# A change to a kernel

A Trainium2 kernel in Tile. Each change is traced through the code before it is run; then its result is given, and at the end why.

## The inputs

From the reference program:

~~~python
D_MODEL = 1024
BATCH = 1
SEQ = 256
DEPTH = 2
N_MIXERS = 2
N_A_LAYERS = (DEPTH + N_MIXERS - 1) // N_MIXERS
N_B_LAYERS = DEPTH // N_MIXERS
D_FF = 4 * D_MODEL
RMS_EPS = 1e-6
ROPE_THETA = 10000.0
N_MOD = 6
D_RNN = 1280
LRU_BLOCKS = 5
LRU_BLOCK = D_RNN // LRU_BLOCKS
CONV_WIDTH = 4
LRU_C = 8.0
N_HEADS = 16
HEAD_DIM = D_MODEL // N_HEADS
KV_DIM = HEAD_DIM
IDX_HEADS = 8
IDX_DIM = 64
TOPK_MAX = 256
Q_BLOCK = 128
B_WIDTHS = (N_HEADS * HEAD_DIM, KV_DIM, KV_DIM, IDX_HEADS * IDX_DIM, IDX_DIM, IDX_HEADS)
B_IN = sum(B_WIDTHS)
B_SPLITS = tuple(int(v) for v in np.cumsum(B_WIDTHS)[:-1])
GRID_W = 64
NA_HEADS = 8
NA_HEAD_DIM = 64
NA_WIN_ROWS = 8
NA_WIN_COLS = 16
NA_WIDTH = NA_HEADS * NA_HEAD_DIM
MLA_HEADS = 8
MLA_Q_RANK = 384
MLA_KV_RANK = 256
MLA_NOPE_DIM = 64
MLA_ROPE_DIM = 32
MLA_V_DIM = 64
MLA_WIDTH = MLA_HEADS * MLA_V_DIM
ROPE_BASE = 10000.0
N_EXPERTS = 16
EC_CAPACITY = 2
EXPERT_FF = 1024
PLE_DIM = 256
IN_COLS = sum(IN_SPLITS)
def setup_inputs(seed=0):
    out = dict(first_inputs(seed))
    for name, value in second_inputs(seed + 1).items():
        if name != "x":
            out[name + "_2"] = value
    return out
def setup_inputs(seed=0):
    import zlib
    import numpy as np
    out = dict(_drawn_inputs(seed))
    spreads = {}
    factors = {'norm_mix_g': 2.783,
     'norm_ffn_g': 2.921,
     'a_conv_b': 3.345,
     'a_gate_r_b': 8.0,
     'a_gate_i_b': 7.833,
     'b_q_norm_g': 8.0,
     'b_k_norm_g': 8.0,
     'norm_mix_2': 7.951,
     'na_rpb_2': 8.0,
     'mla_q_norm_2': 8.0,
     'mla_kv_norm_2': 8.0,
     'norm_moe_2': 7.766,
     'norm_ple_2': 8.0,
     'norm_final_2': 5.653}
    for name, (base, spread) in spreads.items():
        noise = np.random.default_rng([zlib.crc32(name.encode()), seed]).standard_normal(out[name].shape)
        drawn = base * np.exp(spread * noise) if base else spread * noise
        out[name] = __import__('jax').numpy.asarray(drawn.astype(out[name].dtype))
    for name, factor in factors.items():
        out[name] = (out[name] * factor).astype(out[name].dtype)
    return out
~~~

## The kernel

This version passes the check below. Parts that the changes do not touch are left out, as marked.

~~~python
from contextlib import ExitStack
import numpy as np
import concourse.bass as bass
import concourse.tile as tile
from concourse import mybir
from concourse._compat import with_exitstack
F32 = mybir.dt.float32
F32R = mybir.dt.float32r
AF = mybir.ActivationFunctionType
ALU = mybir.AluOpType
AX = mybir.AxisListType
PSUM = bass.MemoryType.PSUM
D = 1024
T = 256
NT = 2
# ... lines 16 to 35 left out
for _n, _w in (("ident", 128), ("iota", 32), ("mla_c", 64), ("mla_s", 64),
# ... lines 37 to 41 left out
def _constants():
# ... lines 43 to 46 left out
    put("ident", np.eye(128, dtype=np.float32))
# ... lines 48 to 124 left out
class Stream:
    def __init__(self, nc, slots, plan):
        self.nc, self.plan, self.free, self.own = nc, plan, list(slots), list(slots)
        self.at = 0
        self.where = {}
        self.want = 0
        self.held = []
        self.back = []
        self.pump()
    def pump(self):
        while self.free and self.at < len(self.plan):
            key, parts = self.plan[self.at]
            slot = self.free.pop(0)
            for view, src in parts:
                DMAK[self.nc.sync.dma_start(out=view(slot), in_=src).ins.name] = key
# ... lines 140 to 144 left out
        slot = self.where.pop(key)
        if any(slot is b for b in self.back):
            self.back = [b for b in self.back if b is not slot]
        elif self.want and any(slot is b for b in self.own):
# ... lines 149 to 157 left out
        out, self.held = self.held[:n], self.held[n:]
# ... lines 159 to 162 left out
    def give(self, slots):
        self.free += slots
        self.pump()
def V3(k, n, off=0):
    return lambda s: s[:, off:off + k * n].rearrange("p (k n) -> p k n", n=n)
def rows(src, k0, k):
    return src[k0 * 128:(k0 + k) * 128, :].rearrange("(k p) n -> p k n", p=128)
@with_exitstack
def body(ctx: ExitStack, tc, A, out, dbg=None):
    nc = tc.nc
    ve, sc, gp, pe = nc.vector, nc.scalar, nc.gpsimd, nc.tensor
    ctx.enter_context(tc.manual_schedule())
    fix = ctx.enter_context(tc.tile_pool(name="fix", bufs=1))
# ... lines 176 to 178 left out
    bankA = [psp.tile([128, 512], F32, name=f"psA{i}") for i in range(4)]
    bankW = [psp.tile([128, 512], F32, name=f"psW{i}") for i in range(4)]
    xt = fix.tile([128, NK, T], F32, name="xt")
    class Parts:
        def __init__(self, halves, part):
            self.halves, self.part = halves, part
        def __getitem__(self, at):
# ... lines 186 to 189 left out
            return self.halves[first // 4][p, slice(o, o + n) if isinstance(c, slice) else o, t]
    def tiles(name, dt, which=None):
        n, shape = {"act": (2, [128, NK, T + 2]), "act2": (2, [128, 8, T]), "spl": (LOOK + 1, [128, 2, SLOT // 2])}[name]
        ts = [fix.tile(shape, dt, name=f"{name}{i}") for i in (which or range(n))]
        if dt == F32:
            return [t.rearrange("p k n -> p (k n)")[:, 0:SLOT] for t in ts]
        return [Parts(ts, i) for i in range(2)] if name == "act2" else ts
    act, act2 = tiles("act", F32R), tiles("act2", F32R)
    misc = fix.tile([128, 5136], F32, name="misc")
# ... lines 199 to 211 left out
    spl = tiles("spl", F32R)
# ... lines 213 to 216 left out
        def matmul(self, *a, **k):
            r = _mm(*a, **k)
            counted["n"] = r.ins.name
            return r
        def transpose(self, *a, **k):
            r = _tr(*a, **k)
            counted["n"] = r.ins.name
            return r
    pe = PEC()
    MARKS.clear()
    def mark(nm):
        MARKS.append((nm, counted["n"]))
# ... lines 229 to 233 left out
    def psA():
        b = bankA.pop(0)
        bankA.append(b)
        return b
# ... lines 238 to 250 left out
    ident = C("ident")
# ... lines 252 to 254 left out
    def load_cols(key, src, c0, n):
        load(key, (V3(NK, n), src[:, c0:c0 + n].rearrange("(k p) n -> p k n", p=128)))
    def load_rows(key, src, k0, k):
        load(key, (V3(k, src.shape[1]), rows(src, k0, k)))
# ... lines 259 to 267 left out
    def load_k512(key, src, c0):
        for i in range(2):
            load(key + (i,), (V3(4, 512), src[512 * i:512 * i + 512, c0:c0 + 512].rearrange("(k p) n -> p k n", p=128)))
    def load_ffn(l, side=lambda j: None):
        for j in range(16):
            load_cols(("f1", l, j), A["ffn_w1"][l], 256 * j, 256)
# ... lines 274 to 286 left out
    def load_in(n, half):
        load_cols(("ain", n, half), A["a_w_in"][n], 256 * half, 256)
# ... lines 289 to 306 left out
    def ada_beside(j):
        for g, n0, n1 in ADA_AT:
            for k in range(NK):
                if j == (ada_step(n0, n1, 4 * k) if k < NBESIDE else n1) // 2 - 1:
                    load_ada_k(1, g, k)
    def ada_step(n0, n1, j):
        return n0 + j * (n1 - n0) // (4 * NBESIDE)
    load_ffn(0, ada_beside)
    for k in range(4):
        load_ada_k(1, 2, k)
    load_k512(("bin", 1), A["b_w_in"], 200)
    load_ada_k(1, 2, 4)
    load_cols(("bin", 0), A["b_w_in"], 0, 200)
    for i in range(2):
        load_k512(("bin", 2 + i), A["b_w_in"], 200 + 512 * (1 + i))
        load_ada_k(1, 2, 5 + i)
    load_ada_k(1, 2, 7)
    for i in range(4):
        load_rows(("bout", i), A["b_w_out"], 2 * i, 2)
    load_ffn(1)
    for l in range(2):
        w = A["w_in_2"][l]
        for k in range(2):
            load_cols(("naqk", l, k, 0), w, 512 * k, 256)
        load_k512(("nav", l), w, 1024)
        for k in range(2):
            load_cols(("naqk", l, k, 1), w, 512 * k + 256, 256)
        for i, n in enumerate((256, 256, 160)):
            load_cols(("lat", l, i), w, 1536 + 256 * i, n)
# ... lines 336 to 344 stand in the diff
        for i in range(4):
            load_rows(("wout", l, i), A["w_out_2"][l], 2 * i, 2)
        for e in range(16):
            if e == 12:
                load_rows(("plew", l), A["ple_w_2"][l], 0, 2)
            for nm in ("1", "3", "2"):
                for i in range(4):
                    load_rows(("moe" + nm, l, e, i), A[f"moe_w{nm}_2"][l, e], 2 * i, 2)
        for i in range(4):
            load_rows(("pleg", l, i), A["ple_gate_w_2"][l], 2 * i, 2)
    sc.dma_start(out=col, in_=A["cols"])
    sc.dma_start(out=con, in_=A["consts"][:, 0:NKEPT])
    gp.dma_start(out=xt, in_=A["xT"])
    st = Stream(nc, ring, plan)
    pieces = []
    def piece(key, view, last):
        pieces.append((key, view, last))
    def piece_cols(key, f, n, last, w=128):
        piece(key, lambda s: V3(NK, n)(s)[:, :, f * 128:f * 128 + w], last)
    def piece_row(key, i, last):
        piece(key, lambda s: s[:, i * 1024:i * 1024 + 1024].rearrange("p (k n) -> p k n", k=1), last)
    def pieces_cols(key):
        for f in range(2):
            piece_cols(key, f, 256, f == 1)
    def pieces_rows(key):
        for i in range(2):
            piece_row(key, i, i == 1)
    def pieces_k512(key):
        for i in range(2):
# ... lines 374 to 385 left out
    for what, n, *half in lru:
        if what == "in":
            pieces_cols(("ain", n, half[0]))
        elif what == "ri":
            pieces_gates(n)
        elif what == "out":
            pieces_rows(("aout", n))
    pieces_ffn(0)
    pieces_k512(("bin", 1))
    for i in range(4):
        piece(("bin", 0), lambda s, i=i: V3(NK, 200)(s)[:, 2 * i:2 * i + 2, :], i == 3)
    for i in range(2):
        pieces_k512(("bin", 2 + i))
    for i in range(4):
        pieces_rows(("bout", i))
    pieces_ffn(1)
    for l in range(2):
        def pieces_qk(j):
            for k in range(2):
                piece_cols(("naqk", l, k, j // 2), j % 2, 256, j % 2 == 1)
        pieces_qk(0)
        pieces_k512(("nav", l))
        for j in range(1, 4):
            pieces_qk(j)
        for i in range(2):
            pieces_cols(("lat", l, i))
        piece_cols(("lat", l, 2), 0, 160, False)
        piece_cols(("lat", l, 2), 1, 160, True, 32)
        for i, nf in enumerate((2, 1)):
            for f in range(nf):
# ... lines 416 to 424 stand in the diff
        for i in range(4):
            pieces_rows(("wout", l, i))
        barriers.add(len(pieces))
        for i in range(4):
            pieces_rows(("pleg", l, i))
    ready, buf_of, pinned = {}, {}, []
    low_by = {"eng": ve}
    pos = {"split": 0, "use": 0}
    def split_next():
        i = pos["split"]
        key, view, last = pieces[i]
        src = view(st.get(key))
        k, n = src.shape[1], src.shape[2]
        buf = spl.pop(0)
        spl.append(buf)
        h, lw = (buf[:, i, 0:k * n].rearrange("p (k n) -> p k n", n=n) for i in range(2))
        sc.activation(out=h, in_=src, func=AF.Copy)
        low_by["eng"].tensor_tensor(out=lw, in0=src, in1=h.bitcast(F32), op=ALU.subtract)
        if last:
            st.done(key)
        ready[i] = (h, lw)
        buf_of[i] = buf
        pos["split"] += 1
    def use_piece(key, lag=0, pin=False):
        i = pos["use"]
        assert pieces[i][0] == key, (pieces[i][0], key)
        while pos["split"] <= i:
            split_next()
        while pos["split"] < len(pieces) and pos["split"] < i + len(spl) - lag and pieces[pos["split"]][0] in st.where:
# ... lines 454 to 465 left out
    def look_ahead(n=LOOK + 1):
        i = pos["use"]
        while pos["split"] < len(pieces) and pos["split"] < i + n and pieces[pos["split"]][0] in st.where:
            split_next()
    def mm3(ps, s_hi, s_lo, m_hi, m_lo, first, last):
        pe.matmul(ps, s_hi, m_hi, start=first, stop=False)
        pe.matmul(ps, s_lo, m_hi, start=False, stop=False)
        pe.matmul(ps, s_hi, m_lo, start=False, stop=last)
    def ws(ps, key, rhs, c0=0, pc=None):
# ... lines 475 to 479 left out
    def wm(banks, key, lhs, k0, ktot, kl=None, pc=None):
# ... lines 481 to 483 left out
        for i in range(kk):
            k = k0 + i
            for tt in range(NT):
                xh = lhs[0][:, kl + i, tt * 128:tt * 128 + 128]
                xl = lhs[1][:, kl + i, tt * 128:tt * 128 + 128]
                for n, b in enumerate(banks[tt]):
# ... lines 490 to 492 left out
    def ws_multi(outs, keys, rhs, behind):
        pcs = [use_piece(k, i) for i, k in enumerate(keys)]
# ... lines 495 to 529 left out
    def last_rows(banks, keys, ms, stages, beside=None):
        pcs = [use_piece(k, i) for i, k in enumerate(keys)]
        def mm(p):
            for c in (2 * p, 2 * p + 1):
                for i, pc in enumerate(pcs):
# ... lines 535 to 551 left out
        sc.activation(out=t, in_=flatc(pair(xt, p)), func=AF.Square)
# ... lines 553 to 575 left out
    def stat():
        nst["ps"] = ps = psA() if nst.get("in_a") else psW()
        for tt in range(NT):
# ... lines 579 to 581 left out
        ve.tensor_scalar(out=v, in0=nst["ps"][:, 0:2], scalar1=1.0 / D, scalar2=EPS, op0=ALU.mult, op1=ALU.add)
        gp.tensor_tensor(out=rr, in0=v, in1=mhalf[:, 0:2], op=ALU.pow)
    def row_of_r():
        ps = nst["ps"]
        for tt in range(NT):
            pe.matmul(ps[:, 128 + 128 * tt:256 + 128 * tt], rr[:, tt:tt + 1].broadcast_to([128, 128]), ident,
                      start=True, stop=True)
        sc.activation(out=rb, in_=ps[:, 128:384], func=AF.Copy)
    def hi_of(dst, a):
        def f(p):
            for c in (2 * p, 2 * p + 1):
                sc.activation(out=dst[0][:, c, 0:T], in_=xt[:, c, :], func=AF.Copy, scale=a[:, c:c + 1])
        return f
    def lo_of(dst, a):
        def f(p):
            for c in (2 * p, 2 * p + 1):
                ve.scalar_tensor_tensor(out=dst[1][:, c, 0:T], in0=xt[:, c, :], scalar=a[:, c:c + 1],
                                        in1=dst[0][:, c, 0:T].bitcast(F32), op0=ALU.mult, op1=ALU.subtract)
        return f
    def raw(add, dst, a):
        hi, lo = hi_of(dst, a), lo_of(dst, a)
        def s0(p):
# ... lines 604 to 608 left out
        def s1(p):
# ... lines 610 to 612 left out
        return [s0, s1]
# ... lines 614 to 617 left out
    def shift_col(dst, b):
        h, lw = (d[:, :, T:T + 2] for d in dst)
        b2 = b.unsqueeze(2).broadcast_to([128, NK, 2])
        sc.activation(out=h, in_=b2, func=AF.Copy)
        ve.tensor_tensor(out=lw, in0=b2, in1=h.bitcast(F32), op=ALU.subtract)
    low = misc[:, 0:2048]
# ... lines 624 to 626 left out
    def normed(dst, a, b, pre):
        for p in range(4):
            pre(p)
            t = tmp()
            for u in range(2):
                c = 2 * p + u
                sc.activation(out=dst[0][:, c, 0:T], in_=z[:, c, :], func=AF.Identity, scale=a[:, c:c + 1], bias=b[:, c:c + 1])
                ve.tensor_scalar(out=t[:, T * u:T * u + T], in0=z[:, c, :], scalar1=a[:, c:c + 1], scalar2=b[:, c:c + 1],
                                 op0=ALU.mult, op1=ALU.add)
            ve.tensor_tensor(out=pair(dst[1], p), in0=t.rearrange("p (c t) -> p c t", t=T),
                             in1=pair(dst[0], p).bitcast(F32), op=ALU.subtract)
# ... lines 638 to 643 left out
    def split_to(hi, lo, ps, a=None):
        if a is None:
            sc.activation(out=hi, in_=ps, func=AF.Copy)
            ve.tensor_tensor(out=lo, in0=ps, in1=hi.bitcast(F32), op=ALU.subtract)
            return
        sc.activation(out=hi, in_=ps, func=AF.Copy, scale=a)
# ... lines 650 to 655 left out
    sc.activation(out=sig, in_=cond, func=AF.Sigmoid)
# ... lines 657 to 662 left out
    def ada_k(ps, l, g, k):
        w = st.get(("ada", l, g, k))
# ... lines 665 to 667 left out
        st.done(("ada", l, g, k))
# ... lines 669 to 674 left out
    def ada_fin(l, g, ps, t=None):
        if t is None:
            t = tmp()
            sc.activation(out=t, in_=ps, func=AF.Copy)
        pt = psW()
        for j in range(4):
            pe.transpose(pt[:, j * 128:j * 128 + 128], t[:, j * 128:j * 128 + 128], ident)
        ada_bias(l, g, pt.rearrange("p (j v q i) -> p v q j i", v=2, q=2, i=32)[:, :, :, :, 0])
    def ada_mm(l, g):
        ps = psW()
# ... lines 685 to 687 left out
    def ada_beside(acc, l, g, k, i):
        w = st.get(("ada", l, g, k))
# ... lines 690 to 695 left out
        elif k == 0:
            sc.activation(out=acc[:, sl], in_=w[:, sl], func=AF.Copy, scale=c)
        else:
            t = early[:, sl]
            sc.activation(out=t, in_=w[:, sl], func=AF.Copy, scale=c)
            gp.tensor_tensor(out=acc[:, sl], in0=acc[:, sl], in1=t, op=ALU.add)
        if i == 3:
            st.done(("ada", l, g, k))
    def ada_sum(acc, l, g):
        ps = keep_bank()
# ... lines 706 to 712 left out
        sc.activation(out=t, in_=ps, func=AF.Copy)
# ... lines 714 to 720 left out
    def ffn(l, side, stages):
# ... lines 722 to 724 left out
        banks = [psA() for _ in range(4)]
# ... lines 726 to 732 left out
        def f2(m, pc):
            for c in range(NK):
                wrow(banks, pc, c, [a[:, m % 8, :] for a in act2], False)
# ... lines 736 to 738 left out
        for n in range(32):
            ps = ps2 if n == 2 else f1(n)
            t = tmp()
            r, s = t[:, 0:T], t[:, T:2 * T]
            b = small(1)
            ve.tensor_tensor(out=r, in0=ps[:, 0:T], in1=rb, op=ALU.mult)
            ve.tensor_copy(b, ps[:, T:T + 1])
            side(n, 0)
            pc = use_piece(("f2", l, (n - 3) // 2)) if n >= 3 else None
            sc.activation(out=r, in_=r, func=AF.Relu, bias=b)
            slot = n % 8
            sc.activation(out=act2[0][:, slot, :], in_=r, func=AF.Square)
            side(n, 1)
            ve.tensor_tensor(out=s, in0=r, in1=r, op=ALU.mult)
            ve.tensor_tensor(out=act2[1][:, slot, :], in0=s, in1=act2[0][:, slot, :].bitcast(F32), op=ALU.subtract)
            if n >= 3:
                f2(n - 3, pc)
        f2(29, use_piece(("f2", l, 14)))
        last_rows(banks, [("f2", l, 15)] * 2, [[a[:, c, :] for a in act2] for c in (6, 7)],
                  stages(add_g(banks, modv(l, 5))), {4: lambda: look_ahead(3)})
    def second(l):
        s0, s1, s2, s3, s4 = st.take(5)
        if l == 0:
            st.give([low, early])
        na_z = misc[:, 2048:5120].rearrange("p (h e) -> p h e", h=8)
        gp.dma_start(out=misc[:, 2048:5120], in_=A["na_z"][l])
        wr = wrt[:, l, :].rearrange("p (k e) -> p k e", e=16)
        gm = VC("norm_moe_2", 8 * l, 8)
        naq_t = s0[:, 0:1024].rearrange("p (c t) -> p c t", t=T)
        nak_t = s0[:, 1024:2048].rearrange("p (c t) -> p c t", t=T)
        na_v = s1[:, 0:1024].rearrange("p (t d) -> p t d", t=NT)
# ... lines 770 to 777 stand in the diff
        krope = sml[:, 128:192].rearrange("p (t n) -> p t n", t=NT)
        mx = sml[:, 192:208].rearrange("p (h t) -> p h t", t=NT)
        rsum = sml[:, 208:224].rearrange("p (t h) -> p t h", t=NT)
        def evac_qk(ps, j, k):
            if k:
                ve.tensor_tensor(out=nak_t[:, j, :], in0=ps[:, 0:256], in1=rb, op=ALU.mult)
            else:
                ve.scalar_tensor_tensor(out=naq_t[:, j, :], in0=ps[:, 0:256], scalar=0.125, in1=rb,
                                        op0=ALU.mult, op1=ALU.mult)
        def f_qk(j, k, between=None):
            ps = psW()
            ws(ps[:, 0:256], ("naqk", l, k, j // 2), act)
            if between:
                between()
            evac_qk(ps, j, k)
        prob = {}
        na_pt = [s4[:, 512 * i:512 * i + 512] for i in range(4)]
        ml_pt = [x[:, o:o + 512] for x, o in ((misc, 4096), (misc, 4608), (s1, 0), (s1, 512))]
        def norm_p(h):
            t = prob[h].rearrange("p (t s) -> p t s", t=NT)
            ri = small(2)
            ve.reciprocal(ri, rsum[:, :, h])
            gp.tensor_tensor(out=t, in0=t, in1=ri.unsqueeze(2).broadcast_to([128, NT, 256]), op=ALU.mult)
        def na_s(h):
            o = 64 * (h % 2)
            ps = psA()
            for tt in range(NT):
                pe.matmul(ps[:, tt * 256:tt * 256 + 256], naq_t[o:o + 64, h // 2, tt * 128:tt * 128 + 128],
                          nak_t[o:o + 64, h // 2, :], start=True, stop=True)
            t = tmp()
            for tt in range(NT):
                sl = slice(256 * tt, 256 * tt + 256)
                e = 128 if tt == 0 else 0
                ve.tensor_tensor_reduce(out=t[:, sl], in0=ps[:, sl], in1=na_z[:, h, e:e + 256], scale=1.0,
                                        scalar=-3.0e38, op0=ALU.add, op1=ALU.max, accum_out=mx[:, h, tt:tt + 1])
            ve.tensor_scalar(out=mx[:, h, :], in0=mx[:, h, :], scalar1=-1.0, scalar2=None, op0=ALU.mult)
            for tt in range(NT):
                sl = slice(256 * tt, 256 * tt + 256)
                sc.activation(out=t[:, sl], in_=t[:, sl], func=AF.Exp, bias=mx[:, h, tt:tt + 1],
                              accum_out=rsum[:, tt, h:h + 1])
            prob[h] = t
            norm_p(h)
# ... lines 820 to 827 stand in the diff
            for tt in range(NT):
                sl = slice(256 * tt, 256 * tt + 256)
                sc.activation(out=t[:, sl], in_=ps[:, sl], func=AF.Exp, scale=96.0 ** -0.5, bias=mx[:, h, tt:tt + 1],
                              accum_out=rsum[:, tt, h:h + 1])
            prob[h] = t
            norm_p(h)
        def att_t(h, pts):
            t = prob.pop(h)
            ps = psW()
            for kc in range(2):
                for tt in range(NT):
                    pe.transpose(ps[:, kc * 256 + tt * 128:kc * 256 + tt * 128 + 128],
                                 t[:, tt * 256 + kc * 128:tt * 256 + kc * 128 + 128], ident)
            pt = pts[h % 4]
            if h % 2:
                ve.tensor_copy(pt, ps)
            else:
                sc.activation(out=pt, in_=ps, func=AF.Copy)
        def att_pv(j, val, pts, c):
            po = psW()
            for kc in range(2):
                for u in range(2):
                    h = 2 * j + u
                    pe.matmul(po[64 * u:64 * u + 64, 0:256], val(kc, h), pts[h % 4][:, kc * 256:kc * 256 + 256],
                              start=kc == 0, stop=kc == 1, tile_position=(0, 64 * u))
            split_to(act2[0][:, c, :], act2[1][:, c, :], po[:, 0:256])
        va = [[psA()], [psA()]]
        prob["va"] = va
        def f_nav(i):
            wm(va, ("nav", l, i // 2), act, 2 * i, 8)
        def v_evac():
            for tt in range(NT):
                sc.activation(out=na_v[:, tt, :], in_=va[tt][0], func=AF.Copy, scale=rr[:, tt:tt + 1])
        ssq = {}
        def f_lat(j):
# ... lines 863 to 865 left out
            split_to(act2[0][:, j, :], act2[1][:, j, :], ps[:, 0:256], g)
            t = s3[:, 256 * j:256 * j + 256]
# ... lines 868 to 871 left out
        def f_ss():
            ps = psW()
            for i, j in enumerate((2, 4)):
# ... lines 875 to 880 left out
            for i, n in enumerate((384, 256)):
# ... lines 882 to 887 left out
        def f_krope():
# ... lines 889 to 894 left out
            sc.activation(out=t[0:32, 0:256], in_=pk[0:32, 0:256], func=AF.Copy)
            ps = psW()
            for tt in range(NT):
                pe.transpose(ps[:, 32 * tt:32 * tt + 32], t[0:32, 128 * tt:128 * tt + 128], ident[0:32, 0:32])
# ... lines 899 to 902 left out
        def rope2(dst, src, tt, H, eng):
# ... lines 904 to 908 left out
            eng.tensor_tensor(out=t1, in0=src, in1=bc(mc[:, tt]), op=ALU.mult)
            for a in range(4):
                b = a ^ 1
                eng.tensor_tensor(out=t2[:, :, 8 * a:8 * a + 8], in0=src[:, :, 8 * b:8 * b + 8],
                                  in1=bc(ms[:, tt, 8 * a:8 * a + 8]), op=ALU.mult)
            eng.tensor_tensor(out=dst, in0=t1, in1=t2, op=ALU.add)
        def f_kpe():
            for tt in range(NT):
                kr = krope[:, tt, :].unsqueeze(1)
                rope2(kr, kr, tt, 1, gp)
                ve.tensor_copy(k_n[:, tt, :, 64:96], krope[:, tt, :].unsqueeze(1).broadcast_to([128, 8, 32]))
        qn_f = q_n.rearrange("p t h e -> p t (h e)")
        def up(ps, pc, c0, n, k):
            for tt in range(NT):
                for i in range(k):
                    lh = act2[0][:, c0 + i, tt * 128:tt * 128 + 128]
                    ll = act2[1][:, c0 + i, tt * 128:tt * 128 + 128]
                    mm3(ps[tt], lh, ll, pc[0][:, i, :], pc[1][:, i, :], i == 0, i == k - 1)
        def f_wq(f):
            ps = psW()
            up([ps[:, 0:256], ps[:, 256:512]], use_piece(("wq", l, f // 2)), 0, 256, 3)
            for tt in range(NT):
                sc.activation(out=qn_f[:, tt, 256 * f:256 * f + 256], in_=ps[:, 256 * tt:256 * tt + 256],
                              func=AF.Copy, scale=rsq[:, tt:tt + 1])
        def f_wkv(f):
            ps = [psW(), psW()]
            up(ps, use_piece(("wkv", l)), 3, 512, 2)
            for tt in range(NT):
                v = ps[tt].rearrange("p (h e) -> p h e", e=128)
                sc.activation(out=k_n[:, tt, 4 * f:4 * f + 4, 0:64], in_=v[:, :, 0:64], func=AF.Copy,
                              scale=rsq[:, 2 + tt:3 + tt])
                ve.tensor_scalar(out=ml_v[:, tt, 4 * f:4 * f + 4, :], in0=v[:, :, 64:128],
                                 scalar1=rsq[:, 2 + tt:3 + tt], scalar2=None, op0=ALU.mult)
        def f_rope_q():
# ... lines 943 to 961 stand in the diff
                             in1=rb.unsqueeze(1).broadcast_to([128, 2, T]), op=ALU.mult)
            sc.activation(out=d, in_=d, func=AF.Tanh, scale=0.5)
        class Pick:
            def __init__(self, part, order):
                self.part, self.order = part, order
# ... lines 967 to 973 stand in the diff
            pc = use_piece((nm, l, f // 2))
            ps = psW()
            for u in range(2):
                ws(ps[:, 256 * u:256 * u + 256], None, src, c0=128 * u, pc=pc)
            gf = g[:, 2 * f:2 * f + 2, :].rearrange("p c t -> p (c t)")
            ve.scalar_tensor_tensor(out=gf, in0=gf, scalar=1.0, in1=ps, op0=ALU.add, op1=ALU.mult)
            if nm == "mlao":
                af = ga[:, 2 * f:2 * f + 2, :].rearrange("p c t -> p (c t)")
                ve.tensor_tensor(out=gf, in0=gf, in1=af, op=ALU.add)
                g3 = g[:, 2 * f:2 * f + 2, :]
                sc.activation(out=pair(act[0], f), in_=g3, func=AF.Copy)
                ve.tensor_tensor(out=pair(act[1], f), in0=g3, in1=pair(act[0], f).bitcast(F32), op=ALU.subtract)
        def na_t(h):
            att_t(h, na_pt)
        def ml_t(h):
            att_t(h, ml_pt)
        def na_pv(j):
            att_pv(j, lambda kc, h: na_v[:, kc, 64 * h:64 * h + 64], na_pt, oa_at[j])
        def ml_pv(j):
            att_pv(j, lambda kc, h: ml_v[:, kc, h, :], ml_pt, ob_at[j])
        mark('na')
        ps = [psW(), psW()]
        pcs = [use_piece(("naqk", l, k, 0), k, True) for k in range(2)]
        for i in range(4):
            for k in (2 * i, 2 * i + 1):
                for j in range(2):
                    mm3(ps[j][:, 0:256], pcs[j][0][:, k, :], pcs[j][1][:, k, :], act[0][:, k, 0:T], act[1][:, k, 0:T],
                        k == 0, k == 7)
            if i == 3:
# ... lines 1003 to 1011 left out
        for k in range(2):
            evac_qk(ps[k], 0, k)
        f_qk(1, 1)
        v_evac()
        na_s(0)
        f_qk(2, 0)
        na_s(1)
        f_qk(2, 1)
        na_t(0)
        na_s(2)
        f_qk(3, 0)
        na_t(1)
        na_s(3)
        f_qk(3, 1)
        for h in range(1, 4):
            if h % 2:
                na_pv(h // 2)
            na_t(h + 1)
            na_s(h + 3)
            f_lat(h - 1)
        na_t(5)
        na_s(7)
        f_lat(3)
        na_pv(2)
        na_t(6)
        f_lat(4)
        mark('lat')
        f_krope()
        na_t(7)
        f_ss()
# ... lines 1042 to 1093 stand in the diff
            wrows(banks, ("wout", l, k // 2), [a[:, k, 0:T] for a in act])
        lps = psW()
        open_group(lps[:, 0:32])
        def add_o(p):
            x_ = flatc(pair(xt, p))
            ve.scalar_tensor_tensor(out=x_, in0=banks[p], scalar=0.5, in1=x_, op0=ALU.mult, op1=ALU.add)
            square_late(p)
        def logits(p):
            for k in (2 * p, 2 * p + 1):
                for tt in range(NT):
                    pe.matmul(lps[:, 16 * tt:16 * tt + 16], xt[:, k, tt * 128:tt * 128 + 128], wr[:, k, :],
                              start=False, stop=k == 7 and tt == 1)
                if k in (4, 6):
                    stat_late(p)
        last_rows(banks, [("wout", l, 3)] * 2, [[a[:, c, 0:T] for a in act] for c in (6, 7)], [add_o, logits])
        rstd()
        plain = tiles("act", F32)
        more = tiles("spl", F32)
        st.give(more)
        extra += more
        dump(4 + 3 * l)
        mark('router')
        lg = small(32).rearrange("p (t e) -> p t e", t=NT)
        nm_ = small(2)
        rs = small(2)
        aff = sml[:, 384:416].rearrange("p (t e) -> p t e", t=NT)
        psv = lps[:, 0:32].rearrange("p (t e) -> p t e", t=NT)
        ve.tensor_reduce(out=nm_, in_=psv, axis=AX.X, op=ALU.max)
        ve.scalar_tensor_tensor(out=nm_, in0=nm_, scalar=-1.0, in1=rr, op0=ALU.mult, op1=ALU.mult)
        for tt in range(NT):
# ... lines 1124 to 1127 left out
        ps = psW()
        for tt in range(NT):
            pe.transpose(ps[0:16, tt * 128:tt * 128 + 128], aff[:, tt, :], ident)
        xn = plain[0][:, 0:2048].rearrange("p (t d) -> p t d", t=NT)
        for tt in range(NT):
            for n in range(2):
                px = psA()
                for c in range(4):
                    pe.transpose(px[:, 128 * c:128 * c + 128], xt[:, 4 * n + c, 128 * tt:128 * tt + 128], ident)
                sc.activation(out=xn[:, tt, 512 * n:512 * n + 512], in_=px, func=AF.Copy, scale=rr[:, tt:tt + 1])
        extra.append(flatc(xt))
        st.give(extra[-1:])
# ... lines 1140 to 1142 left out
        src = ps[0:16, 0:256]
        for _ in range(4):
            ve.max(out=mx8[0:16], in_=src)
            ve.match_replace(out=af_t, in_to_replace=mx8[0:16], in_values=src, imm_value=-1.0)
            src = af_t
# ... lines 1148 to 1152 left out
        ps = psW()
        for tt in range(NT):
            pe.transpose(ps[:, 16 * tt:16 * tt + 16], sl_[:, tt * 128:tt * 128 + 128], ident[0:16, 0:16])
        slot = small(32).rearrange("p (t e) -> p t e", t=NT)
# ... lines 1157 to 1164 left out
        o4 = misc[:, 4096:5120]
# ... lines 1166 to 1176 left out
        def scatter_mat(g):
# ... lines 1178 to 1184 left out
            for tt in range(NT):
                pe.transpose(ps[:, 128 * tt:128 * tt + 128], t[:, 128 * tt:128 * tt + 128], ident)
# ... lines 1187 to 1193 left out
        for e in range(16):
            mark(f'e{e}')
            g, el = e // 4, e % 4
            if e == 15:
# ... lines 1198 to 1200 left out
                for tt in range(NT):
                    sl = slice(128 * tt, 128 * tt + 128)
                    ve.tensor_scalar(out=dg[:, sl], in0=ident, scalar1=rms[:, tt:tt + 1], scalar2=None, op0=ALU.mult)
            ph = psW()
            for j, nm in enumerate(("1", "3")):
                for i in range(4):
                    key = ("moe" + nm, l, e, i)
                    w = V3(2, 1024)(st.get(key))
# ... lines 1209 to 1213 left out
                    st.done(key)
# ... lines 1215 to 1227 left out
            for j in range(2):
                pe.transpose(ps[:, 128 * j:128 * j + 128], hs[:, 256 + 128 * j:384 + 128 * j], ident)
            ht = tmp()
            sc.activation(out=ht[:, 0:256], in_=ps[:, 0:256], func=AF.Copy)
            po = psW()
            for i in range(4):
                key = ("moe2", l, e, i)
                w = V3(2, 1024)(st.get(key))
# ... lines 1236 to 1241 left out
                st.done(key)
                if e == 15:
                    add_x(4 + i)
            for q in range(4):
                if q % 2:
                    ve.tensor_copy(o4[32 * el:32 * el + 32, 256 * q:256 * q + 256], po[32 * q:32 * q + 32, 0:256])
                else:
                    sc.activation(out=o4[32 * el:32 * el + 32, 256 * q:256 * q + 256], in_=po[32 * q:32 * q + 32, 0:256],
                                  func=AF.Copy)
            if e == 12:
                st.hold(2)
            if e == 13:
                st.reclaim(extra + [low] * l)
            if e == 14 and l == 0:
                st.hold(3)
            if el == 3:
                if g == 0:
                    banks = [psA() for _ in range(4)]
# ... lines 1260 to 1263 left out
                if e == 15:
                    act[:], act2[:], spl[:] = tiles("act", F32R), tiles("act2", F32R), tiles("spl", F32R)
# ... lines 1266 to 1268 left out
                    def ple_in(p):
                        for c in (2 * p, 2 * p + 1):
                            sc.activation(out=act[0][:, c, 0:T], in_=chunk(banks, c), func=AF.Copy, scale=gple[:, c:c + 1])
# ... lines 1272 to 1278 left out
            if e == 13:
                hold = st.take(2)
# ... lines 1281 to 1283 left out
                w = V3(2, 1024)(st.get(("plew", l)))
                for p in range(4):
# ... lines 1286 to 1291 left out
                    sc.activation(out=flatc(pair(pw, p)), in_=ps, func=AF.Copy, scale=0.5)
                st.done(("plew", l))
# ... lines 1294 to 1315 left out
        else:
            nf = VC("norm_final")
            po = [[psA(), psA()], [psA(), psA()]]
            fx = misc[:, 0:2048].rearrange("p (c t) -> p c t", t=T)
# ... lines 1320 to 1324 left out
            def fin_c(p):
                if p >= 2:
                    stat_late(p)
                for c in (2 * p, 2 * p + 1):
                    for tt in range(NT):
                        pe.transpose(po[tt][c // 4][:, 128 * (c % 4):128 * (c % 4) + 128],
                                     fx[:, c, 128 * tt:128 * tt + 128], ident)
# ... lines 1332 to 1334 left out
            ot = misc[:, 2048:4096].rearrange("p (t d) -> p t d", t=NT)
            for n in range(2):
                for tt in range(NT):
# ... lines 1338 to 1340 left out
                    else:
                        sc.activation(out=o_, in_=po[tt][n], func=AF.Copy, scale=r)
                    nc.sync.dma_start(out=out[tt * 128:tt * 128 + 128, 512 * n:512 * n + 512], in_=o_)
        nst["in_a"] = False
        if l == 0:
            st.held += hold
        else:
            st.give(hold)
# ... lines 1349 to 1357 left out
    sc.activation(out=tb_, in_=tb_, func=AF.Exp)
# ... lines 1359 to 1374 left out
    st.hold(4)
# ... lines 1376 to 1393 left out
    held = st.take(4)
# ... lines 1395 to 1401 left out
    bx = Chunks(0, [misc[:, 0:2048], misc[:, 2048:3072]])
    bg, br_, bi_ = Chunks(0, held), Chunks(10, held), Chunks(20, held)
    xbp = [misc[:, 4096 + 520 * i:4616 + 520 * i].rearrange("p (c t) -> p c t", t=T + 4) for i in range(2)]
# ... lines 1405 to 1407 left out
    banks = [psA() for _ in range(4)]
    open_banks(banks)
    hT2 = [[a[:, 2 * i:2 * i + 2, :] for a in act2] for i in range(4)]
# ... lines 1411 to 1413 left out
    def lru_g1(n):
# ... lines 1415 to 1417 left out
        sc.activation(out=gbf, in_=pss["g"], func=AF.Copy)
        sc.activation(out=t, in_=gbf, func=AF.Square)
# ... lines 1420 to 1424 left out
        sc.activation(out=z, in_=z, func=AF.Tanh, scale=float(np.sqrt(2.0 / np.pi)))
        ve.scalar_tensor_tensor(out=gbf, in0=z, scalar=1.0, in1=gbf, op0=ALU.add, op1=ALU.mult)
    def lru_ri(n, g):
        pc = use_piece(("ag", n))
        ps = psW()
        for f in range(2):
            ws(ps[:, f * 256:f * 256 + 256], None, hT2[n % 2], c0=f * 128, pc=pc)
        dst = br_ if g == 0 else bi_
        for f in range(2):
            c = 2 * n + f
            sc.activation(out=dst(c)[:, 0, :], in_=ps[:, f * 256:f * 256 + 256], func=AF.Tanh, scale=0.5,
# ... lines 1436 to 1450 left out
        sc.activation(out=r_, in_=r_, func=AF.Sqrt)
# ... lines 1452 to 1460 left out
    def lru_y(n):
        y = hT2[2 + n % 2]
        sc.activation(out=y[0], in_=bg(2 * n, 2), func=AF.Copy, scale=0.25)
# ... lines 1464 to 1469 left out
    def lru_evac(n):
        if n == 0:
            for f in range(2):
                sc.activation(out=xbp[0][:, f, 4:4 + T], in_=two[f][:, 0:T], func=AF.Copy)
            return
        sc.activation(out=xbp[n % 2][:, :, 4:4 + T], in_=pss[0].rearrange("p (c t) -> p c t", t=T), func=AF.Copy)
# ... lines 1476 to 1491 left out
    def lru_xc(n):
        h = hT2[n % 2]
        sc.activation(out=h[0], in_=bx(2 * n, 2), func=AF.Copy)
        ve.tensor_tensor(out=h[1], in0=bx(2 * n, 2), in1=h[0].bitcast(F32), op=ALU.subtract)
    zbuf = [held[3][:, 1536:2048], misc[:, 2560:3072]]
# ... lines 1497 to 1558 left out
    st.give(held)
    dump(0)
    mark('ffn0')
    acc = misc[:, 0:2048]
    acc_t = []
    def ada_side(n, at):
# ... lines 1565 to 1574 left out
        if n == 24 and at:
            st.hold(3)
    def last0(add):
        def s0(p):
            add(p)
            square_late(p)
        return [s0]
# ... lines 1582 to 1590 left out
    at = [3584]
    dup, dup2 = take_cols(misc, at, NT, 2, 64), take_cols(misc, at, NT, 2, 64)
    gq = take_cols(misc, at, 128)
    cq, sq, ck, sk = [take_cols(misc, at, NT, 64) for _ in range(4)]
    wv, m8 = take_cols(misc, at, NT, 8), take_cols(misc, at, NT, 8)
    rq, rsum, tmx = [take_cols(misc, at, NT, 16) for _ in range(3)]
    vq = take_cols(misc, at, NT, 8)
    kvr, kv2, kv3 = [take_cols(misc, at, 2) for _ in range(3)]
# ... lines 1599 to 1617 left out
    held = st.take(3)
# ... lines 1619 to 1634 left out
    s0, s1, s2 = held
    q_n = s0.rearrange("p (t h e) -> p t h e", t=NT, e=64)
    o_n = s0.rearrange("p (t d) -> p t d", t=NT)
    q_t = z
    diag = misc[:, 0:2048].rearrange("p (t h s) -> p t h s", t=NT, h=8)
    relu = {}
    qi_n = s1[:, 0:1024].rearrange("p (t h e) -> p t h e", t=NT, e=64)
    qi_t = s1[:, 1024:2048].rearrange("p (c t) -> p c t", t=T)
    p_buf = [s1[:, 384 * i:384 * i + 384] for i in range(4)]
    pt_buf = [misc[:, 2048 + 384 * i:2432 + 384 * i] for i in range(4)]
    at = [0]
    kk_n = take_cols(s2, at, NT, 256)
    k_t, ki_t = take_cols(s2, at, T), take_cols(s2, at, T)
    work = take_cols(s2, at, NT, T)
    def rope(dst, src, c, s, H, eng=ve):
# ... lines 1650 to 1654 left out
        eng.tensor_tensor(out=t1, in0=src, in1=bc(c), op=ALU.mult)
        eng.tensor_tensor(out=t2[:, :, 0:32], in0=src[:, :, 32:64], in1=bc(s[:, 0:32]), op=ALU.mult)
        eng.tensor_tensor(out=t2[:, :, 32:64], in0=src[:, :, 0:32], in1=bc(s[:, 32:64]), op=ALU.mult)
        eng.tensor_tensor(out=dst, in0=t1, in1=t2, op=ALU.add)
# ... lines 1659 to 1661 left out
    def k_side(i):
        if i == 0:
# ... lines 1664 to 1667 left out
            for h in range(8):
                if h % 2:
                    sc.activation(out=diag[:, 1, h, :], in_=ident, func=AF.Copy, scale=wv[:, 1, h:h + 1])
                else:
                    ve.tensor_scalar(out=diag[:, 1, h, :], in0=ident, scalar1=wv[:, 1, h:h + 1], scalar2=None, op0=ALU.mult)
            for h in range(8):
                gp.tensor_scalar(out=diag[:, 0, h, :], in0=ident, scalar1=wv[:, 0, h:h + 1], scalar2=None, op0=ALU.mult)
# ... lines 1675 to 1688 left out
    bi = [[psA()], [psA()]]
    for i in range(4):
        wm(bi, ("bin", 1, i // 2), act, 2 * i, 8)
    for tt in (1, 0):
        rope(qi_n[:, tt], bi[tt][0].rearrange("p (h e) -> p h e", e=64), dc[:, tt], dsn[:, tt], 8)
    ada_k(ab, 1, 2, 4)
    bk = [[psA()], [psA()]]
    for i in range(4):
        wm(bk, ("bin", 0), act, 2 * i, 8)
    for tt in range(NT):
        sc.activation(out=kk_n[:, tt, 0:200], in_=bk[tt][0][:, 0:200], func=AF.Copy)
    k_side(0)
    def k_transposes(i):
        ps = psW()
        for tt in range(NT):
            pe.transpose(ps[:, tt * 128:tt * 128 + 128], (dup, dup2)[i][:, tt].rearrange("p u n -> p (u n)"), ident)
        sc.activation(out=(ki_t, k_t)[i], in_=ps[:, 0:256], func=AF.Copy)
    def heads_t(dst, src, c2):
        ps = psW()
        for c in range(2):
            for tt in range(NT):
                h = 4 * c2 + 2 * c
                pe.transpose(ps[:, c * 256 + tt * 128:c * 256 + tt * 128 + 128],
                             src[:, tt, h:h + 2, :].rearrange("p h e -> p (h e)"), ident)
        sc.activation(out=flat2(dst[:, 2 * c2:2 * c2 + 2, :]), in_=ps, func=AF.Copy)
# ... lines 1714 to 1716 left out
        ps = psW()
# ... lines 1718 to 1723 left out
        sc.activation(out=t, in_=ps[:, 0:n], func=AF.Relu, scale=0.125)
# ... lines 1725 to 1728 left out
    def select(beside):
        tiles = [(tt, work[:, tt, 0:span(tt)], score[:, 256 - 256 * tt:256 - 256 * tt + span(tt)],
                  causal[:, tt, 0:span(tt)]) for tt in (1, 0)]
        for tt, w, sc_, ca in tiles:
            ve.tensor_tensor(out=w, in0=sc_, in1=ca, op=ALU.add)
        for i in range(8):
            for tt, w, sc_, ca in tiles:
                ve.max(out=m8[:, tt], in_=w)
            for tt, w, sc_, ca in tiles:
                ve.match_replace(out=w, in_to_replace=m8[:, tt], in_values=w, imm_value=-3.0e38)
            beside(i)
        for tt, w, sc_, ca in tiles:
            ve.tensor_scalar(out=w, in0=w, scalar1=-2.0e38, scalar2=NEG, op0=ALU.is_gt, op1=ALU.mult)
        for tt, w, sc_, ca in tiles:
            ve.tensor_tensor(out=w, in0=w, in1=ca, op=ALU.add)
    def q_evac(hh, ps):
        sq_ = [tmp() for _ in range(NT)]
        for tt in range(NT):
            sc.activation(out=q_n[:, tt, 8 * hh:8 * hh + 8].rearrange("p h e -> p (h e)"), in_=ps[tt][0], func=AF.Copy)
# ... lines 1748 to 1750 left out
        for tt in range(NT):
            ve.tensor_reduce(out=rq[:, tt, 8 * hh:8 * hh + 8], in_=sq_[tt].rearrange("p (h e) -> p h e", e=64),
                             axis=AX.X, op=ALU.add)
    def q_rope(hh, tts=range(NT), eng=ve):
        for tt in tts:
            src = q_n[:, tt, 8 * hh:8 * hh + 8]
            rope(src, src, cq[:, tt], sq[:, tt], 8, eng)
    rqv = rq.rearrange("p t (u h) -> p t u h", u=2)
    def q_norm(hh):
        for tt in range(NT):
# ... lines 1761 to 1764 left out
    bq = [[psA()], [psA()]]
# ... lines 1766 to 1787 left out
    bq1 = [[psA()], [psA()]]
# ... lines 1789 to 1797 left out
    for c2 in range(2):
        heads_t(q_t, q_n, c2)
    mark('dsa_att')
    def dsa_s(j):
        ps = [psW(), psW()]
        for tt in (1, 0):
            sl = slice(0, 256) if tt else slice(256, 384)
            for u in range(2):
                o = 64 * u
                pe.matmul(ps[u][:, sl], q_t[o:o + 64, j, tt * 128:tt * 128 + 128], k_t[o:o + 64, 0:span(tt)],
# ... lines 1808 to 1829 left out
    def dsa_t(j):
        for u in range(2):
# ... lines 1832 to 1834 left out
            for i in range(3):
                pe.transpose(ps[:, 128 * i:128 * i + 128], t[:, 128 * i:128 * i + 128], ident)
            if u:
                sc.activation(out=pt_buf[h % 4], in_=ps[:, 0:384], func=AF.Copy)
            else:
                ve.tensor_copy(pt_buf[h % 4], ps[:, 0:384])
    def dsa_pv(j):
        po = psW()
        for tt, kcs in ((1, (0, 1)), (0, (0,))):
# ... lines 1844 to 1849 left out
        split_to(act2[0][:, j, :], act2[1][:, j, :], po[:, 0:256])
    ob = [psA() for _ in range(4)]
    ada_k(ab, 1, 2, 6)
    for j in range(10):
# ... lines 1854 to 1858 left out
        if j == 2:
            at_ = early[:, 0:512]
            sc.activation(out=at_, in_=ab, func=AF.Copy)
# ... lines 1862 to 1868 left out
        if j == 3:
            heads_t(q_t, q_n, 2)
        if j == 5:
            heads_t(q_t, q_n, 3)
# ... lines 1873 to 1882 left out
        if 3 <= j < 9:
            wrows(ob, ("bout", (j - 3) // 2), [a[:, j - 3, :] for a in act2])
# ... lines 1885 to 1887 left out
    last_rows(ob, [("bout", 3)] * 2, [[a[:, c, :] for a in act2] for c in (6, 7)],
              raw(add_g(ob, modv(1, 2)), act, fA))
    st.give(held)
    dump(2)
    mark('ffn1')
    def side1(n, at):
        if n == 25 and at:
            st.hold(5)
# ... lines 1896 to 1918 left out
~~~

## The check

Each version is built for the chip and then run in the instruction-level simulator with its race detector on. The run must end, and the outputs must be finite and agree with the reference within bounds. A version can fail by a data race, a semaphore race, a deadlock, NaN or inf, wrong values, a read of memory that it has not written, or a refusal by the build. The simulator fills memory that was never written with NaN and refuses most reads of bytes that still belong to an earlier tile. Tile gives a tile its slot at its first write; tiles of one tag take their slots in the order in which the code first writes them, while other ready work may be reordered; a deadlock over slots is found when the kernel is built. The race detector takes semaphore waits and drains, with what follows from them, as order. Queue order serves between TensorE's matmuls and transposes, except in the row-tile case below; on another engine it does not order a compute instruction's write after an earlier compute instruction's read, whatever the distance. It also counts as data races, when nothing orders them, two engines on one PSUM bank and 32-partition quadrant, reads included; two matmuls from different row tiles of one tiling mode into one bank and quadrant; and two Pool instructions in which different Q7 cores both read or both write the same 16 partitions, the cores being counted from each operand's start partition. A wait on an engine's compute instruction covers its earlier compute instructions. Most reads of SBUF or PSUM bytes last written under another tensor's name are refused, padding included.

## Change 1, to the kernel above

~~~diff
--- before.py
+++ after.py
@@ -336,9 +336,9 @@
         for i, n in enumerate((512, 256)):
             load(("wq", l, i), (V3(3, n), A["mla_wq_up_2"][l][:, 512 * i:512 * i + n].rearrange("(k p) n -> p k n", p=128)))
         load_rows(("wkv", l), A["mla_wkv_up_2"][l], 0, 2)
-        for i in range(8):
-            load_cols(("gate", l, i), w, 2208 + 256 * i, 256)
-        for nm in ("na", "mla"):
+        for u, nm in enumerate(("na", "mla")):
+            for i in range(4 * u, 4 * u + 4):
+                load_cols(("gate", l, i), w, 2208 + 256 * i, 256)
             for i in range(2):
                 load((nm + "o", l, i), (V3(4, 512), A[f"w_{nm}_o_2"][l][:, 512 * i:512 * i + 512]
                                         .rearrange("(k p) n -> p k n", p=128)))
@@ -416,9 +416,9 @@
                 piece(("wq", l, i), lambda s, f=f, n=256 * nf: V3(3, n)(s)[:, :, f * 256:f * 256 + 256], f == nf - 1)
         for f in range(2):
             piece(("wkv", l), lambda s, f=f: V3(2, 1024)(s)[:, :, f * 512:f * 512 + 512], f == 1)
-        for i in range(8):
-            pieces_cols(("gate", l, i))
-        for nm in ("nao", "mlao"):
+        for u, nm in enumerate(("nao", "mlao")):
+            for i in range(4 * u, 4 * u + 4):
+                pieces_cols(("gate", l, i))
             for i in range(2):
                 for f in range(2):
                     piece((nm, l, i), lambda s, f=f: V3(4, 512)(s)[:, :, f * 256:f * 256 + 256], f == 1)
@@ -770,8 +770,7 @@
         ml_v = s1[:, 1024:2048].rearrange("p (t h e) -> p t h e", t=NT, e=64)
         q_n = s2[:, 0:1536].rearrange("p (t h e) -> p t h e", t=NT, e=96)
         k_n = s3[:, 0:1536].rearrange("p (t h e) -> p t h e", t=NT, e=96)
-        q_t = s4[:, 0:2048].rearrange("p (h t) -> p h t", t=T)
-        k_t = misc[:, 2048:4096].rearrange("p (h t) -> p h t", t=T)
+        qk_t = [x.rearrange("p (w h t) -> p w h t", w=2, t=T) for x in (s4, misc[:, 2048:4096])]
         ga = s0[:, 0:2048].rearrange("p (c t) -> p c t", t=T)
         gb = s2[:, 0:2048].rearrange("p (c t) -> p c t", t=T)
         rsq = sml[:, 96:100]
@@ -820,8 +819,8 @@
         def ml_s(h):
             ps = psA()
             for tt in range(NT):
-                pe.matmul(ps[:, tt * 256:tt * 256 + 256], q_t[0:96, h, tt * 128:tt * 128 + 128],
-                          k_t[0:96, h, :], start=True, stop=True)
+                q, k = (qk_t[h // 4][0:96, w, h % 4, :] for w in range(2))
+                pe.matmul(ps[:, tt * 256:tt * 256 + 256], q[:, tt * 128:tt * 128 + 128], k, start=True, stop=True)
             t = tmp()
             ve.tensor_reduce(out=mx[:, h, :], in_=ps.rearrange("p (t s) -> p t s", t=NT), axis=AX.X, op=ALU.max)
             ve.tensor_scalar(out=mx[:, h, :], in0=mx[:, h, :], scalar1=-(96.0 ** -0.5), scalar2=None, op0=ALU.mult)
@@ -943,19 +942,23 @@
             for tt in range(NT):
                 pe_ = q_n[:, tt, :, 64:96]
                 rope2(pe_, pe_, tt, 8, gp)
-        def f_qkt(src, dst, h2):
-            ps = psA()
-            for h in range(2):
-                for tt in range(NT):
-                    o = h * 256 + tt * 128
-                    pe.transpose(ps[0:96, o:o + 128], src[:, tt, 2 * h2 + h, :], ident)
-            sc.activation(out=dst[0:96, 2 * h2:2 * h2 + 2, :].rearrange("p h t -> p (h t)"), in_=ps[0:96, :], func=AF.Copy)
-        def f_gate(i):
+        def f_qkt(h2):
+            for w, src in enumerate((q_n, k_n)):
+                ps = psA()
+                for h in range(2):
+                    for tt in range(NT):
+                        o = h * 256 + tt * 128
+                        pe.transpose(ps[0:96, o:o + 128], src[:, tt, 2 * h2 + h, :], ident)
+                h = 2 * (h2 % 2)
+                sc.activation(out=qk_t[h2 // 2][0:96, w, h:h + 2, :].rearrange("p h t -> p (h t)"), in_=ps[0:96, :], func=AF.Copy)
+        def f_gate(i, between=None):
             dst = ga if i < 8 else gb
             ps = psW()
             for u in range(2):
                 ws(ps[:, 256 * u:256 * u + 256], ("gate", l, i // 2), act)
                 i += 1
+                if between and u == 0:
+                    between()
             j = (i - 2) % 8
             d = dst[:, j:j + 2, :]
             ve.tensor_tensor(out=d, in0=ps.rearrange("p (c t) -> p c t", t=T),
@@ -967,7 +970,7 @@
             def __getitem__(self, at):
                 p, c, t = at
                 return self.part[p, self.order[c], t]
-        oa_at, ob_at = (5, 6, 7, 0), (1, 2, 3, 4)
+        oa_at, ob_at = (5, 6, 7, 4), (0, 1, 2, 3)
         oa, ob = [Pick(a, oa_at) for a in act2], [Pick(a, ob_at) for a in act2]
         def f_out(nm, f):
             src, g = (oa, ga) if nm == "nao" else (ob, gb)
@@ -1042,52 +1045,54 @@
         f_kpe()
         for i in range(3):
             f_wq(i)
-        na_pv(3)
         f_rope_q()
         for i in range(2):
             f_wkv(i)
         mark('mla')
         f_gate(0)
-        f_qkt(q_n, q_t, 0)
-        f_qkt(k_n, k_t, 0)
+        na_pv(3)
+        f_qkt(0)
         f_gate(2)
         ml_s(0)
-        f_qkt(q_n, q_t, 1)
-        f_qkt(k_n, k_t, 1)
+        f_qkt(1)
         ml_s(1)
         f_gate(4)
-        f_qkt(q_n, q_t, 2)
-        f_qkt(k_n, k_t, 2)
+        f_qkt(2)
         ml_t(0)
         ml_s(2)
         f_gate(6)
-        f_qkt(q_n, q_t, 3)
-        f_qkt(k_n, k_t, 3)
-        st.give([s3])
+        f_qkt(3)
         ml_t(1)
         ml_s(3)
+        st.give([s3, s4])
+        extra = [misc[:, 2048:4096]]
         for h in range(4, 8):
-            f_gate(2 * h)
+            if h < 6:
+                f_out("nao", 2 * h - 8)
+                f_out("nao", 2 * h - 7)
+            else:
+                f_gate(2 * h - 4)
+            if h == 6:
+                extra += tiles("act2", F32, [1])
+                st.give(extra[-1:])
             ml_t(h - 2)
             if h % 2 == 0:
                 ml_pv(h // 2 - 2)
             ml_s(h)
-        extra = [misc[:, 2048:4096]]
-        st.give([s4] + extra)
-        f_out("nao", 0)
+        st.give(extra[0:1])
+        f_gate(12)
         ml_t(6)
-        ml_pv(2)
-        f_out("nao", 1)
         ml_t(7)
-        f_out("nao", 2)
-        ml_pv(3)
-        st.give([s1])
-        f_out("nao", 3)
+        def last_pv():
+            ml_pv(2)
+            ml_pv(3)
+            st.give([s1])
+        f_gate(14, last_pv)
         mark('o')
         for f in range(4):
             f_out("mlao", f)
-        extra += tiles("act2", F32)
-        st.give([s0, s2] + extra[1:])
+        extra += tiles("act2", F32, [0])
+        st.give([s0, s2] + extra[-1:])
         banks = [psA() for _ in range(4)]
         open_banks(banks)
         for k in range(6):
~~~

### Trace

1. The hunks, in order.
   - Plan: `gate` 0-3, `nao` 0-1, `gate` 4-7, `mlao` 0-1 replaces `gate` 0-7, `nao`, `mlao`.
   - Pieces: the same reordering.
   - Views: `q_t` (`s4`) and `k_t` (`misc[2048:4096]`) become `qk_t[0]` on `s4` for heads 0-3 and `qk_t[1]` on `misc` for heads 4-7, each holding q and k.
   - `ml_s` reads the new views.
   - `f_qkt` does q and k together through two `psA` banks; `f_gate` gains `between`.
   - `oa_at` becomes (5,6,7,4), `ob_at` becomes (0,1,2,3): `act2` chunks.
   - Schedule: `na_pv(3)` moves after `f_gate(0)`, `f_out("nao")` moves into the head loop, `s3`, `s4`, `act21` and `s1` are given to the stream at new places.

2. Does use order equal piece order? `f_gate(i)` takes key `i // 2` twice. `f_gate(0,2,4,6)` consumes gates 0,1,2,3. At h=4 `f_out("nao",0)` and `("nao",1)` take `nao` 0; at h=5 f=2,3 take `nao` 1. At h=6 `f_gate(2 * h - 4)` is `f_gate(8)`, gate 4; h=7 gives `f_gate(10)`, gate 5. Then `f_gate(12)` and `f_gate(14)` take gates 6 and 7, then `mlao` 0-1. The assertion `pieces[i][0] == key` holds throughout, and the plan lists the same order, so a full ring never waits on a key behind an unused one.

3. Shapes of the views. A slot is 2048 floats (`V3(NK, 256)` and `misc[:, 0:2048]` agree), so w=2, t=256 leaves h=4. `f_qkt(0)` writes `qk_t[0]` at q 0:512, k 1024:1536; `f_qkt(1)` writes q 512:1024, k 1536:2048; `f_qkt(2)` and `(3)` do the same in `misc[2048:4096]`. The inner `h` loop ends before `h = 2 * (h2 % 2)`, and the next w resets it. `ml_s(5)` reads `qk_t[1]`, head 1, partitions 0:96, written by `f_qkt(2)` already. `ml_s(1)` reads head 1 of `qk_t[0]` from `f_qkt(0)`. `ml_s(3)` follows `f_qkt(1)`. All reads have an earlier write under the same tensor.

4. Does `f_qkt(0)` destroy the window-attention probabilities in `s4`? `na_pt[i] = s4[:, 512 * i:...]`. `na_pv(3)` reads heads 6 and 7, thus `na_pt[2]`, `na_pt[3]`, bytes 1024:2048 in elements. The k half of `f_qkt(0)` writes 1024:1536. The diff places `na_pv(3)` directly before `f_qkt(0)`, so the copy is a later write to the same tile and the tracked dependency makes it wait for the matmuls. Similarly `f_qkt(2)` writes over `na_z` only after `na_s(7)`.

5. `na_v` is `s1[:, 0:1024]`, and `ml_pt[2]`, `ml_pt[3]` lie on it. Is `na_pv(3)` now too late? The first writer is `ml_t(2)` at h=4, well after. Closed. `f_gate(0)` writing `ga` in `s0` overlaps `naq_t`, which `na_s(7)` read last; `na_pv(3)` does not read `s0`.

6. `act2` chunks. Latents occupy chunks 0-4 (`f_lat(j)` writes j); `f_wq` reads 0-2, `f_wkv` reads 3 and 4. `na_pv(3)` now writes chunk `oa_at[3] = 4`. It stands after both `f_wkv` calls, so the latent is consumed first; in the old position it would not have been. `ml_pv(0)` at h=4 writes chunk 0, after `f_wq`. Do oa and ob collide? {5,6,7,4} against {0,1,2,3}: disjoint, and split exactly at `first // 4`, the index of the half tile. That matters in the next step.

7. Early surrender of `act21`. At h=6 `tiles("act2", F32, [1])` makes a new tile of that name and gives it to the stream, whose DMA writes it. Which accesses to the old tile come later? Chunks 4-7 were the oa chunks, last read by `f_out("nao",3)` at h=5. Later `ml_pv(1)`, `(2)`, `(3)` write chunks 1, 2, 3, in half 0, and `f_out("mlao")` reads only half 0. So every accessor of the old `act21` precedes the DMA in program order, and no slot cycle forms. `[0]` is a non-empty list, so `which or range(n)` selects index 0 for the second call, made after the last `mlao`.

8. The other gives. `s3` holds `k_n`, last read in `f_qkt(3)`; `s4` is last read by `ml_s(3)`; the give follows both. `misc[2048:4096]` is given after `ml_s(7)`. `s1` goes inside `last_pv`, after `ml_pv(3)`, which finishes with `ml_v` and `ml_pt`. `s0`, `s2` go after `mlao`. Each stream DMA is a write tracked against those reads. The list `extra` ends as misc, act21, act20, the same membership as before; `extra[0:1]` and `extra[-1:]` pass the same objects, so the `is` tests in `done` still match.

9. Is `gb` on `s2` written over a live `q_n`? First write is `f_gate(8)` at h=6; `q_n` was last read in `f_qkt(3)`. `f_out("nao", f)` needs `ga` chunks 2f, 2f+1: all eight exist after `f_gate(6)`. `act` is rewritten only by `mlao`, after `f_gate(14)` has read it.

10. `last_pv` inside `f_gate(14)`. The gate bank is W_k with columns 0:256 done; `ml_pv(2)` and `ml_pv(3)` take W_{k+1} and W_{k+2} of four. The second `ws` then fills 256:512 of W_k with its own start. The Trainium skill's PSUM page says a `first_mm` clears only the bits, not data, so the finished half survives. No bank comes round while open.

11. Probability buffers: `ml_t(4)` writes `ml_pt[0]` at h=6 after `ml_pv(0)` at h=4. `ml_t(6)` and `ml_t(7)` write `ml_pt[2]`, `ml_pt[3]` after `ml_pv(1)`. `ml_pv(2)` needs 0, 1, still intact. Each `ml_s(h)` from 4 on still follows `ml_t(h-2)`, so live `tmp` buffers do not grow, and `f_gate` and `f_out` take none.

12. PSUM banks in `f_qkt`: two of four `psA` banks, each evacuated by ScalarE. A later writer of a bank gets a wait on that evacuation. `ml_s` and the transposes all start at partition 0 with K of 96 or 128, so no new pair of row tiles shares a bank.

13. Late effect: slot rotation differs by e=13, where `reclaim(extra + ...)` collects extras. At that point 24 `moe` entries (e 14 and 15) precede `pleg`. Whether an extra could hold a `pleg` load depends on the ring size and `reclaim`, in omitted lines; the printed lines show the same slots given in total by the end of attention, so no fault follows.

14. Forecast: no printed line yields a fault. The riskiest new access is the DMA into `act21` at h=6 while attention still runs; it is closed by `oa_at, ob_at = (5, 6, 7, 4), (0, 1, 2, 3)`, which leaves half 1 to oa alone, with its last use at h=5. The remaining doubt is the unseen reclaim. The version is expected to pass.

Verdict before the run: it passes the check (chance of passing: 83 in 100).

### Result

The version passed the check.

## Why change 1 passed

A near version deadlocked:

~~~text
DeadlockException: Deadlock detected!
Tile act21_8383 (needed by I-8386, InstDMACopy from kernel.py::139) is waiting for a slot of tag 'act21' (without tag= or offset=, a tile's tag is its name) of pool 'fix' (bufs=1); all of that tag's slots are held by act21_8032.
If the tiles on a line above must be live at the same time, raise bufs= for their tag or give some of them another tag.
  line 1922, in kernel: with _tile.TileContext(nc) as tc:
~~~

From that version to this one:

~~~diff
--- before.py
+++ after.py
@@ -1075,5 +1075,4 @@
             if h == 6:
                 extra += tiles("act2", F32, [1])
-                act2[0].halves[1] = None; act2[1].halves[1]=None
                 st.give(extra[-1:])
             ml_t(h - 2)
@@ -1094,5 +1093,4 @@
             f_out("mlao", f)
         extra += tiles("act2", F32, [0])
-        extra += tiles("act2", F32)
         st.give([s0, s2] + extra[-1:])
         banks = [psA() for _ in range(4)]
~~~

The most exposed point is the early hand-over of the half tile `act21`. At h=6 `extra += tiles("act2", F32, [1])` creates a new tile of that name, and `st.give(extra[-1:])` lets the stream's DMA write it.

That is safe for the old tile because `oa_at, ob_at = (5, 6, 7, 4), (0, 1, 2, 3)` puts every `oa` chunk in half 1. Its last use is `f_out("nao", 3)` at h=5, and all later `ml_pv` writes go to half 0.

The other half is created later by `extra += tiles("act2", F32, [0])`, which leaves the `act21` already in the stream alone.

The near version followed that line with `extra += tiles("act2", F32)`, making both names again, so its `extra[-1:]` was a second `act21`. The message has a DMA needing `act21_8383` while `act21_8032` holds the only slot of tag `act21` (`bufs=1`). The holder is likely the tile given at h=6, which stays in the stream's rotation and is written and read again later, so it cannot be released before the DMA that waits.

The slot rule comes from the message. The two `= None` assignments only drop references; the printed lines give them no part in the cycle, but no run separates them.

The trace in hindsight. The forecast was right. Step 7 decided it: the old `act21` has its last accessor at h=5, and `[0]` selects only the other half in the second call. Step 6 supports it by showing that the `oa` and `ob` chunks divide exactly at the half-tile border. Step 13 rested on left-out lines, the ring size and `reclaim`; the pass settles that doubt for the checker, as well as the unprinted parts of `use_piece` and `ws` on which steps 2 and 11 lean. Nothing was run on a chip.

To carry over. When a half of a split buffer is handed to a weight stream early, check that every later use falls in the other half, and that its name is not created again while the stream still rotates through the first tile of a one-slot tag.
